# Term-by-term ordering of the split-precision matmuls in the Strassen up and down products

A Trainium2 kernel in Tile, reviewed for correctness before it was run.

## The reference

~~~python
import jax, jax.numpy as jnp
from jax import lax
import numpy as np
D_MODEL = 1024
BATCH = 1
SEQ = 512
DEPTH = 2
HEAD_DIM = 64
FOX_HEADS = 8
NSA_HEADS = 8
NSA_KV_HEADS = 2
NSA_GROUP = NSA_HEADS // NSA_KV_HEADS
CMP_BLOCK = 32
CMP_STRIDE = 16
CMP_HIDDEN = 4 * HEAD_DIM
SEL_BLOCK = 64
SEL_TOPK = 16
WINDOW = 512
Q_BLOCK = 128
ROPE_THETA = 500000.0
ROPE_DIM = HEAD_DIM // 4
D_FF = 4 * D_MODEL
RMS_EPS = 1e-6
FORGET_BIAS_INIT = 3.0
FORCE_SCORE = 1e6
NEG_BIG = -1e30
FOX_W = FOX_HEADS * HEAD_DIM
NSA_W = NSA_HEADS * HEAD_DIM
KV_W = NSA_KV_HEADS * HEAD_DIM
SPLITS = (FOX_W, FOX_W, FOX_W, FOX_HEADS, NSA_W, 6 * KV_W, 3 * NSA_HEADS, D_MODEL, D_MODEL)
D_IN = sum(SPLITS)
kernel_name = 'hybrid_fox_nsa_block'
def rmsnorm(x, g):
    xf = x.astype(jnp.float32)
    y = xf * lax.rsqrt(jnp.mean(xf * xf, axis=-1, keepdims=True) + RMS_EPS)
    return (y * g.astype(jnp.float32)).astype(x.dtype)
def partial_rope(t, pos):
    half = ROPE_DIM // 2
    inv = ROPE_THETA ** (-jnp.arange(half, dtype=jnp.float32) / half)
    ang = pos.astype(jnp.float32)[:, None] * inv[None, :]
    cos, sin = jnp.cos(ang), jnp.sin(ang)
    x1 = t[..., :half].astype(jnp.float32)
    x2 = t[..., half:ROPE_DIM].astype(jnp.float32)
    rot = jnp.concatenate([x1 * cos - x2 * sin, x2 * cos + x1 * sin], axis=-1)
    return jnp.concatenate([rot.astype(t.dtype), t[..., ROPE_DIM:]], axis=-1)
def to_heads(t, n):
    B, T, _ = t.shape
    return t.reshape(B, T, n, HEAD_DIM).transpose(0, 2, 1, 3)
def from_heads(o):
    B, H, T, dh = o.shape
    return o.transpose(0, 2, 1, 3).reshape(B, T, H * dh)
def n_cmp_blocks(T):
    return (T - CMP_BLOCK) // CMP_STRIDE + 1
def cmp_end_positions(T):
    return jnp.arange(n_cmp_blocks(T)) * CMP_STRIDE + CMP_BLOCK - 1
def cmp_to_sel_matrix(T):
    nc, n_sel = n_cmp_blocks(T), T // SEL_BLOCK
    cs = np.arange(nc) * CMP_STRIDE
    ce = cs + CMP_BLOCK
    ss = np.arange(n_sel) * SEL_BLOCK
    se = ss + SEL_BLOCK
    ov = np.clip(np.minimum(ce[:, None], se[None, :]) - np.maximum(cs[:, None], ss[None, :]), 0, None)
    return (ov / CMP_BLOCK).astype(np.float32)
def fox_attention(q, k, v, log_f):
    B, H, T, dh = q.shape
    c = jnp.cumsum(log_f, axis=-1)
    nb = T // Q_BLOCK
    qb = q.reshape(B, H, nb, Q_BLOCK, dh).transpose(2, 0, 1, 3, 4)
    cb = c.reshape(B, H, nb, Q_BLOCK).transpose(2, 0, 1, 3)
    kpos = jnp.arange(T)
    scale = HEAD_DIM ** -0.5
    def block(args):
        i, qi, ci = args
        qpos = i * Q_BLOCK + jnp.arange(Q_BLOCK)
        s = jnp.einsum('bhqd,bhkd->bhqk', qi, k, preferred_element_type=jnp.float32) * scale
        s = s + ci[..., :, None] - c[..., None, :]
        s = jnp.where(kpos[None, :] <= qpos[:, None], s, -jnp.inf)
        p = jax.nn.softmax(s, axis=-1)
        return jnp.einsum('bhqk,bhkd->bhqd', p.astype(v.dtype), v)
    out = lax.map(block, (jnp.arange(nb), qb, cb))
    return out.transpose(1, 2, 0, 3, 4).reshape(B, H, T, dh)
def compress_blocks(t, pos_emb, w1, b1, w2, b2):
    B, G, T, dh = t.shape
    nc = n_cmp_blocks(T)
    idx = np.arange(nc)[:, None] * CMP_STRIDE + np.arange(CMP_BLOCK)[None, :]
    blocks = t[:, :, idx, :] + pos_emb
    flat = blocks.reshape(B, G, nc, CMP_BLOCK * dh)
    return jax.nn.gelu(flat @ w1 + b1) @ w2 + b2
def nsa_attention(q, kc, vc, ks, vs, kw, vw):
    B, G, R, T, dh = q.shape
    n_sel = T // SEL_BLOCK
    top = min(SEL_TOPK, n_sel)
    nb = T // Q_BLOCK
    scale = HEAD_DIM ** -0.5
    cmp_end = cmp_end_positions(T)
    sel_map = jnp.asarray(cmp_to_sel_matrix(T))
    ks_blocks = ks.reshape(B, G, n_sel, SEL_BLOCK, dh)
    vs_blocks = vs.reshape(B, G, n_sel, SEL_BLOCK, dh)
    pad = ((0, 0), (0, 0), (WINDOW, 0), (0, 0))
    kw_pad = jnp.pad(kw, pad)
    vw_pad = jnp.pad(vw, pad)
    gather = jax.vmap(jax.vmap(lambda blocks, ix: blocks[ix]))
    qb = q.reshape(B, G, R, nb, Q_BLOCK, dh).transpose(3, 0, 1, 2, 4, 5)
    sel_ids = jnp.arange(n_sel)
    blk_start = sel_ids * SEL_BLOCK
    def block(args):
        i, qi = args
        q0 = i * Q_BLOCK
        qpos = q0 + jnp.arange(Q_BLOCK)
        s = jnp.einsum('bgrqd,bgnd->bgrqn', qi, kc, preferred_element_type=jnp.float32) * scale
        valid_c = cmp_end[None, :] <= qpos[:, None]
        p_c = jax.nn.softmax(jnp.where(valid_c, s, NEG_BIG), axis=-1) * valid_c
        o_c = jnp.einsum('bgrqn,bgnd->bgrqd', p_c.astype(vc.dtype), vc)
        imp = jnp.einsum('bgrqn,ns->bgqs', p_c, sel_map)
        future = blk_start[None, :] > qpos[:, None]
        forced = (sel_ids[None, :] == (qpos // SEL_BLOCK)[:, None]) | (sel_ids[None, :] == 0)
        imp = jnp.where(future, -1.0, jnp.where(forced, FORCE_SCORE, imp))
        _, idx = lax.top_k(imp, top)
        kg = gather(ks_blocks, idx).reshape(B, G, Q_BLOCK, top * SEL_BLOCK, dh)
        vg = gather(vs_blocks, idx).reshape(B, G, Q_BLOCK, top * SEL_BLOCK, dh)
        kpos = (idx[..., None] * SEL_BLOCK + jnp.arange(SEL_BLOCK)).reshape(B, G, Q_BLOCK, top * SEL_BLOCK)
        valid_s = kpos <= qpos[None, None, :, None]
        s = jnp.einsum('bgrqd,bgqkd->bgrqk', qi, kg, preferred_element_type=jnp.float32) * scale
        p_s = jax.nn.softmax(jnp.where(valid_s[:, :, None], s, -jnp.inf), axis=-1)
        o_s = jnp.einsum('bgrqk,bgqkd->bgrqd', p_s.astype(vg.dtype), vg)
        kwin = lax.dynamic_slice_in_dim(kw_pad, q0, WINDOW + Q_BLOCK, axis=2)
        vwin = lax.dynamic_slice_in_dim(vw_pad, q0, WINDOW + Q_BLOCK, axis=2)
        kpos_w = q0 - WINDOW + jnp.arange(WINDOW + Q_BLOCK)
        diff = qpos[:, None] - kpos_w[None, :]
        valid_w = (kpos_w[None, :] >= 0) & (diff >= 0) & (diff < WINDOW)
        s = jnp.einsum('bgrqd,bgkd->bgrqk', qi, kwin, preferred_element_type=jnp.float32) * scale
        p_w = jax.nn.softmax(jnp.where(valid_w, s, -jnp.inf), axis=-1)
        o_w = jnp.einsum('bgrqk,bgkd->bgrqd', p_w.astype(vwin.dtype), vwin)
        return o_c, o_s, o_w
    o_c, o_s, o_w = lax.map(block, (jnp.arange(nb), qb))
    unblock = lambda o: o.transpose(1, 2, 3, 0, 4, 5).reshape(B, G, R, T, dh)
    return unblock(o_c), unblock(o_s), unblock(o_w)
def hybrid_layer(x, norm_mix, w_in, b_forget, cmp_pos, cmp_w1, cmp_b1, cmp_w2, cmp_b2,
                 w_o_fox, w_o_nsa, w_out, norm_mlp, w_up, w_down):
    B, T, _ = x.shape
    h = rmsnorm(x, norm_mix)
    proj = h @ w_in
    q_a, k_a, v_a, f_a, q_b, kv_b, g_b, gate_a, gate_b = jnp.split(
        proj, np.cumsum(SPLITS)[:-1].tolist(), axis=-1)
    log_f = jax.nn.log_sigmoid((f_a + b_forget).astype(jnp.float32)).transpose(0, 2, 1)
    o_a = fox_attention(to_heads(q_a, FOX_HEADS), to_heads(k_a, FOX_HEADS), to_heads(v_a, FOX_HEADS), log_f)
    y_a = from_heads(o_a) @ w_o_fox
    pos = jnp.arange(T)
    q_n = partial_rope(to_heads(q_b, NSA_HEADS), pos).reshape(B, NSA_KV_HEADS, NSA_GROUP, T, HEAD_DIM)
    kc, vc, ks, vs, kw, vw = [to_heads(t, NSA_KV_HEADS) for t in jnp.split(kv_b, 6, axis=-1)]
    kc = compress_blocks(kc, cmp_pos[0], cmp_w1[0], cmp_b1[0], cmp_w2[0], cmp_b2[0])
    kc = partial_rope(kc, cmp_end_positions(T))
    vc = compress_blocks(vc, cmp_pos[1], cmp_w1[1], cmp_b1[1], cmp_w2[1], cmp_b2[1])
    ks = partial_rope(ks, pos)
    kw = partial_rope(kw, pos)
    o_c, o_s, o_w = nsa_attention(q_n, kc, vc, ks, vs, kw, vw)
    g = jax.nn.sigmoid(g_b).reshape(B, T, NSA_HEADS, 3).transpose(0, 2, 1, 3)
    g = g.reshape(B, NSA_KV_HEADS, NSA_GROUP, T, 3)
    o_n = g[..., 0:1] * o_c + g[..., 1:2] * o_s + g[..., 2:3] * o_w
    y_b = from_heads(o_n.reshape(B, NSA_HEADS, T, HEAD_DIM)) @ w_o_nsa
    mixed = jax.nn.sigmoid(gate_a) * y_a + jax.nn.sigmoid(gate_b) * y_b
    x = x + mixed @ w_out
    h = rmsnorm(x, norm_mlp)
    return x + jnp.square(jax.nn.relu(h @ w_up)) @ w_down
def setup_inputs(seed: int = 0) -> dict:
    key = jax.random.key(seed)
    ks = jax.random.split(key, 17)
    f32 = jnp.float32
    nrm = lambda k, shape, fan_in: jax.random.normal(k, shape, f32) * fan_in ** -0.5
    return {
        'x': jax.random.normal(ks[0], (BATCH, SEQ, D_MODEL), f32),
        'norm_mix': 1.0 + 0.02 * jax.random.normal(ks[1], (DEPTH, D_MODEL), f32),
        'w_in': nrm(ks[2], (DEPTH, D_MODEL, D_IN), D_MODEL),
        'b_forget': FORGET_BIAS_INIT + 0.1 * jax.random.normal(ks[3], (DEPTH, FOX_HEADS), f32),
        'cmp_pos': 0.02 * jax.random.normal(ks[4], (DEPTH, 2, CMP_BLOCK, HEAD_DIM), f32),
        'cmp_w1': nrm(ks[5], (DEPTH, 2, CMP_BLOCK * HEAD_DIM, CMP_HIDDEN), CMP_BLOCK * HEAD_DIM),
        'cmp_b1': 0.02 * jax.random.normal(ks[6], (DEPTH, 2, CMP_HIDDEN), f32),
        'cmp_w2': nrm(ks[7], (DEPTH, 2, CMP_HIDDEN, HEAD_DIM), CMP_HIDDEN),
        'cmp_b2': 0.02 * jax.random.normal(ks[8], (DEPTH, 2, HEAD_DIM), f32),
        'w_o_fox': nrm(ks[9], (DEPTH, FOX_W, D_MODEL), FOX_W),
        'w_o_nsa': nrm(ks[10], (DEPTH, NSA_W, D_MODEL), NSA_W),
        'w_out': nrm(ks[11], (DEPTH, D_MODEL, D_MODEL), D_MODEL),
        'norm_mlp': 1.0 + 0.02 * jax.random.normal(ks[12], (DEPTH, D_MODEL), f32),
        'w_up': nrm(ks[13], (DEPTH, D_MODEL, D_FF), D_MODEL),
        'w_down': 0.5 * nrm(ks[14], (DEPTH, D_FF, D_MODEL), D_FF),
        'norm_final': 1.0 + 0.02 * jax.random.normal(ks[15], (D_MODEL,), f32),
    }
def reference(x, norm_mix, w_in, b_forget, cmp_pos, cmp_w1, cmp_b1, cmp_w2, cmp_b2,
              w_o_fox, w_o_nsa, w_out, norm_mlp, w_up, w_down, norm_final):
    for l in range(DEPTH):
        x = hybrid_layer(x, norm_mix[l], w_in[l], b_forget[l], cmp_pos[l], cmp_w1[l], cmp_b1[l],
                         cmp_w2[l], cmp_b2[l], w_o_fox[l], w_o_nsa[l], w_out[l],
                         norm_mlp[l], w_up[l], w_down[l])
    return rmsnorm(x, norm_final)
_drawn_inputs = setup_inputs
def setup_inputs(seed=0):
    import zlib
    import numpy as np
    out = dict(_drawn_inputs(seed))
    spreads = {}
    factors = {'norm_mix': 6.233,
     'b_forget': 3.511,
     'cmp_pos': 8.0,
     'cmp_b1': 8.0,
     'cmp_b2': 7.141,
     'norm_mlp': 3.565,
     'norm_final': 2.855}
    for name, (base, spread) in spreads.items():
        noise = np.random.default_rng([zlib.crc32(name.encode()), seed]).standard_normal(out[name].shape)
        drawn = base * np.exp(spread * noise) if base else spread * noise
        out[name] = __import__('jax').numpy.asarray(drawn.astype(out[name].dtype))
    for name, factor in factors.items():
        out[name] = (out[name] * factor).astype(out[name].dtype)
    return out
~~~

## The kernel before

This version passed the check below.

Parts that the change does not touch are left out, as marked.

~~~python
from collections import deque
from contextlib import ExitStack
import numpy as np
import concourse.bacc as bacc
import concourse.bass as bass
import concourse.tile as tile
from concourse import mybir
from concourse.bass_utils import run_bass_kernel_spmd
F32 = mybir.dt.float32
F32R = mybir.dt.float32r
AF = mybir.ActivationFunctionType
OP = mybir.AluOpType
AX = mybir.AxisListType
L = 2
D = 1024
T = 512
KT = D // 128
NB = T // 128
HD = 64
NEG = -1e30
BIG = 3.0e38
SWAP = [8, 9, 10, 11, 12, 13, 14, 15, 0, 1, 2, 3, 4, 5, 6, 7] + list(range(16, 32))
C_QA, C_KA, C_VA, C_F, C_QB = 0, 512, 1024, 1536, 1544
C_KC, C_VC, C_KS, C_VS, C_KW, C_VW = (2056 + 128 * i for i in range(6))
C_G, C_GA, C_GB = 2824, 2848, 3872
COLS = dict(b1=4, b2k=1, pos_k=16, pos_v=16, w2k=256, w2v=128, bf=8, b2v=64)
OFF, N_SMALL = {}, 0
# ... lines 28 to 30 left out
CONST = dict(ident=128, tri=128, mask=512, cmask=128, rowv=4, ccmp=64, scmp=64)
COFF, N_CONST = {}, 0
# ... lines 33 to 66 left out
def layout(a):
# ... lines 68 to 70 left out
    for l in range(L):
# ... lines 72 to 96 left out
        s["b2k"] = np.tile(a["cmp_b2"][l, 0], 2)[:, None]
# ... lines 98 to 120 left out
class Body:
    def __init__(self, ctx, tc, nc, a):
        self.tc, self.nc, self.a = tc, nc, a
        P = lambda name, bufs, **kw: ctx.enter_context(tc.tile_pool(name=name, bufs=bufs, **kw))
# ... lines 125 to 128 left out
    BUFS = dict(raw=2, wh=2, wl=2, u2=8, o2=8, va=4, t2=12, kd=2, kk=1, zz=4, pt=10, long=2, q2=3, vn=1, e=2, cp=2, a4=1, tmp=3,
                hl=2, r=1, crs=1, zc=4, tt=1, tf=1, small=1, cc=1, s4=6, big=1, g4=2)
    TINY = dict(s4=(4, 12), sm=(4, 8), g4=(4, 2), s16=(16, 2), s32=(32, 5), z=(32, 1), th=(96, 1), gates=(96, 1))
    def t(self, tag, shape, dt=F32, name=None):
# ... lines 133 to 140 left out
        if tag in ("tmp", "small") and n < T:
            v = self.sb.tile([128, T], dt, name=name or tag, tag=tag, bufs=self.BUFS[tag])[:, :n]
# ... lines 143 to 150 left out
        return self.sb.tile(shape, dt, name=name or tag, tag=tag, bufs=bufs)
    LOCAL = "kd", "kk", "q2", "vn", "hl", "zz", "pt", "t2", "zc", "tt"
    part = "a0"
    def p(self, tag):
# ... lines 155 to 159 left out
        return self.ps.tile([128, 512], F32, name="ps_" + tag, tag=tag, bufs=2)
# ... lines 161 to 194 left out
    raws = deque()
    def gemm(self, ps, w, k0, xs, ks=8, start=True, stop=True):
        h, lo = w
        mm = self.nc.tensor.matmul
# ... lines 199 to 208 left out
    LEAD = 1
    def block(self, src, xs, done, tag="mm"):
        w = self.weights(src)
        ps = self.p(tag)
# ... lines 213 to 217 left out
    def make_u(self, x, g, k):
# ... lines 219 to 222 left out
        return h, lo
    def sumsq(self, x, acc, last=False, behind=None):
        nc = self.nc
        n = x.shape[-1]
# ... lines 227 to 243 left out
    def rstd(self, acc, tags=("O", "O"), wait=iter(()), exp=True, copy=True, R=None):
# ... lines 245 to 247 left out
        for i, t in enumerate(acc):
            for b in range(n):
                nc.tensor.matmul(ps[:, 2 * b:2 * b + 2], t[:, b * 128:(b + 1) * 128], self.ones2,
                                 start=i == 0 and b == 0, stop=i == len(acc) - 1, skip_group_check=True)
        v, s, y, z = (self.t("s4", [128, NB], name=k)[:, :n] for k in "vsyz")
        nc.vector.tensor_scalar(v, ps[:, 0:2 * n:2], 1.0 / D, 1e-6, op0=OP.mult, op1=OP.add)
        if not copy:
            for _ in range(3):
                nc.tensor.matmul(ps[:, 128:256], v[:, :1].to_broadcast([128, 128]), self.ident, start=True, stop=True)
        nc.scalar.activation(s, v, AF.Sqrt)
        if exp:
# ... lines 259 to 267 left out
        for ps in rows:
            for b in range(n):
                nc.tensor.matmul(ps[:, b * 128:(b + 1) * 128], rc[:, b:b + 1].to_broadcast([128, 128]), self.ident,
                                 start=True, stop=True)
        if R is None:
            R = self.t("r", [128, T], name="R")[:, :128 * n]
        nc.scalar.copy(R, ps)
        return (R, rc) if copy else (rows[0], R)
    def token_proj(self, srcs, n, banks, u):
        mm = self.nc.tensor.matmul
        for c in range(4):
            first = len(srcs[c]) == 2
            parts = []
            for j in range(2):
                x = None
                if len(u) <= 2 * c + j:
                    x = self.first_u(u, 2 * c + j)
                if x is not None and not first:
                    self.acc = self.sumsq(x, self.acc, True)
                if first:
                    h, lo = self.weights(srcs[c][j], n)
                    parts.append((h[:, :n], lo[:, :n]))
                    self.acc = self.sumsq(x, self.acc, True, behind=h)
            if not first:
                h, lo = self.weights(srcs[c][0], 2 * n)
                if n == 512 and c == 1:
                    self.setup(len(srcs[0]) == 2)
                parts = [(h[:, j * n:(j + 1) * n], lo[:, j * n:(j + 1) * n]) for j in range(2)]
            for j in range(2):
                uh, ul = u[2 * c + j]
                h, lo = parts[j]
                first, last = c == 0 and j == 0, c == 3 and j == 1
                for b in range(NB):
                    s = slice(b * 128, (b + 1) * 128)
                    mm(banks[b][:, :n], uh[:, s], h, start=first, stop=False)
                    mm(banks[b][:, :n], uh[:, s], lo, start=False, stop=False)
                    mm(banks[b][:, :n], ul[:, s], h, start=False, stop=last)
                if j == 0:
                    self.ahead()
# ... lines 307 to 326 left out
    def k_pair(self, x, kd=None):
        hl = self.hilo(x, 1.0)
        if kd is None:
            t = self.t("kd", [128, 2, 2, T], F32R)
            kd = [t[:, 0], t[:, 1]]
# ... lines 332 to 335 left out
        return kd
    def q_pair(self, x, fox=False, keep=None):
        hl = self.hilo(x, 0.125)
        if keep is not None:
            keep.append(hl)
        q2 = self.t("q2", [128, 2, T], F32R)
# ... lines 342 to 347 left out
        qx = self.two("o2", "qx")
        for e, t in enumerate(qx):
            if self.late:
                self.nc.gpsimd.tensor_copy(t[64:128, :1], self.rc[64:128, :1])
# ... lines 352 to 355 left out
    def scores(self, u):
        nc = self.nc
        q, k = u["q"](), u["k"]()
        E = self.t("e", [128, 1536], name="E")
        sm = self.t("s4", [128, NB], name="sm")
        u["E"] = []
        for i in range(NB):
# ... lines 363 to 365 left out
            qs = q[:, i * 128:(i + 1) * 128]
            nc.tensor.matmul(ps[:, :w], qs, k[:, 0, :w], start=True, stop=False)
            if "qx" in u:
                qs = u["qx"]()[:, i * 128:(i + 1) * 128]
            nc.tensor.matmul(ps[:, :w], qs, k[:, 1, :w], start=False, stop=True)
            e = E[:, 64 * i * (i + 1):64 * (i + 1) * (i + 2)]
            mx = self.t("s4", [128, 1], name="mx")
# ... lines 373 to 383 left out
    def transposes(self, u):
        nc = self.nc
        E = u["E"]
        u["pt"] = []
        for g in range(3):
            ps = self.p("PT")
            todo = self.PT_BLOCKS[g]
            for j, (i, b) in enumerate(todo):
                nc.tensor.transpose(ps[:, j * 128:(j + 1) * 128], E[i][:, b * 128:(b + 1) * 128], self.ident)
            n = 128 * len(todo)
            h, lo = (self.t("t2", [128, T], F32R, name=k) for k in ("pth", "ptl"))
# ... lines 395 to 398 left out
    def values(self, u):
        nc = self.nc
        O = self.p("O")
        pt = u["pt"]
        for b, g, o, n in ((0, 0, 0, 512), (1, 1, 0, 384), (2, 2, 0, 256), (3, 2, 256, 128)):
            for f in range(2):
                nc.tensor.matmul(O[:, T - n:], u["v"](b), pt[g][f][:, o:o + n], start=b == 0 and f == 0,
                                 stop=b == 3 and f == 1)
            yield
        u["after"](O)
    def out_half(self, O, o, e):
        nc = self.nc
        t = self.t("tmp", [128, T])
        s, f = slice(64 * e, 64 * e + 64), slice(64 * (1 - e), 64 * (1 - e) + 64)
        nc.scalar.copy(t[s], O[f])
        nc.vector.tensor_add(o[s], O[s], t[s])
# ... lines 415 to 444 left out
    def pair_scores(self, u):
        nc = self.nc
        q, kk, br, e, other = u["q"](), u["kk"](), u["br"], u["e"], u["other"]
        E = self.t("e", [128, 1536], name="E")
# ... lines 449 to 457 left out
        for i in range(br, NB):
# ... lines 459 to 461 left out
            for f in range(2):
                if i == 0:
                    nc.tensor.matmul(ps[:, :256].rearrange("p (b c) -> p b c", b=2), qs, kk[:, :, f, :128],
                                     start=f == 0, stop=f == 1)
                else:
                    nc.tensor.matmul(ps[:, :n], qs, kk[:, br, f, :n], start=f == 0, stop=f == 1)
            if i == 0:
                soft(u, ps[:, :128], E[:, :128], 0)
# ... lines 470 to 479 left out
    PT_BLOCKS = ([(0, 0), (1, 0), (2, 0), (3, 0)], [(1, 1), (2, 1), (3, 1)], [(2, 2), (3, 2), (3, 3)])
    def pair_transposes(self, u):
        nc = self.nc
        e = u["e"]
        if e == 0:
            u["pt"] = []
        for g, todo in enumerate(self.PT_BLOCKS):
            n = 128 * len(todo)
            ps = self.p("PT")
            for j, (i, b) in enumerate(todo):
                nc.tensor.transpose(ps[:, j * 128:(j + 1) * 128], u["E"][i][:, b * 128:(b + 1) * 128], self.ident)
            if e == 0:
                u["pt"].append([self.t("pt", [128, 2, T], F32R, name=k) for k in ("pth", "ptl")])
# ... lines 493 to 498 left out
    def pair_values(self, u):
# ... lines 500 to 507 left out
        O = O[0]
        for k, (b, g, c, bank, q) in enumerate([(0, 0, 0, 0, 0), (0, 0, 256, 1, 0), (1, 1, 0, 0, 128), (1, 1, 128, 1, 0),
                                                (2, 2, 0, 1, 0), (3, 2, 256, 1, 128)]):
            v = u["v"](b)
            for f in range(2):
                nc.tensor.matmul(O[:, bank, :, q:], v, pt[g][f][:, :, c:c + 256 - q],
                                 start=br == 0 and b == 0 and f == 0, stop=False)
            if k % 2:
                yield
        if br == 1:
            u["after"](O)
    def compress(self, kc, vc, small, l):
        nc, a = self.nc, self.a
        A = []
# ... lines 522 to 537 left out
        def load(c):
            for i, raw in enumerate(self.two("o2", "w1", F32) if c < 8 else ()):
                nc.sync.dma_start(raw, a["w1"][l, i, c].rearrange("p j m -> p (j m)"))
                loaded.append(raw)
        load(0)
        load(1)
        for c in range(0, 8, 2):
# ... lines 545 to 549 left out
            for j in range(4):
                jj = 2 * c + j
                for i in range(2):
                    nc.tensor.matmul(hp[64 * i:64 * i + 64, :256], A[i][jj // 8][:, jj % 8],
                                     w[j // 2 * 2 + i][:, j % 2 * 256:(j % 2 + 1) * 256],
                                     start=jj == 0, stop=jj == 15)
# ... lines 556 to 561 left out
        for c in range(2):
            nc.tensor.transpose(pt[:, c * 128:(c + 1) * 128], h[:, c * 128:(c + 1) * 128], self.ident)
        bias = self.t("s4", [128, 4], name="bias")
        nc.vector.tensor_add(bias, pt[:, 31:256:64], small[:, OFF["b1"]:OFF["b1"] + 4])
# ... lines 566 to 573 left out
        G = self.t("tmp", [128, 4, 64], name="G")
        nc.vector.scalar_tensor_tensor(G, x3, 1.0, g, op0=OP.add, op1=OP.mult)
        G = G.rearrange("p (c i) n -> p c i n", c=2)
# ... lines 577 to 583 left out
        for c in range(2):
            nc.tensor.matmul(ps[:, :64], w2k[:, c * 128:(c + 1) * 128], G[:, c, 0], start=c == 0, stop=c == 1)
        pv = ps[:, 128:]
        for hk in range(2):
            for c in range(2):
                nc.tensor.matmul(pv[:, hk * 64:hk * 64 + 64],
                                 Gv[:, c, hk].rearrange("p r n -> p (r n)"),
                                 w2v[:, c * 64:(c + 1) * 64], start=c == 0, stop=c == 1)
# ... lines 592 to 599 left out
        for e in range(2):
            s = slice(64 * e, 64 * e + 64)
            z = self.kcz[s, :, :, 64 + 32 * e:96 + 32 * e]
            nc.scalar.copy(z[:, :, 0], k2[s])
# ... lines 604 to 608 left out
        for k in range(4):
            s = slice(32 * k, 32 * k + 32)
            z = self.vz[s, :, k % 2]
            nc.scalar.copy(z[:, :, :64], v[s])
            nc.vector.tensor_sub(z[:, :, 64:], v[s], z[:, :, :64].bitcast(F32))
    def cmp_probs(self, hk, hl):
        nc = self.nc
        sc = self.p("S")
        for p in range(2):
            k = self.kcz[:, hk, :, 64 - 64 * p:192 - 64 * p]
            for i, (f, e) in enumerate(((0, 0), (0, 1), (1, 0))):
                nc.tensor.matmul(sc, k[:, f], hl[2 * hk + p][:, e], start=p == 0 and i == 0, stop=p == 1 and i == 2)
        s = self.t("tmp", [128, T])
        nc.scalar.copy(s, sc)
        pt = self.p("PT")
        for b in range(NB):
            sl = slice(b * 128, (b + 1) * 128)
            nc.tensor.transpose(pt[:, sl], s[:, sl], self.ident)
        x = self.t("tmp", [128, T])
        cm = self.const("cmask").rearrange("p (b n) -> p b n", b=NB)[:, :, None, :].to_broadcast([128, NB, 4, 32])
# ... lines 629 to 642 left out
        for b in range(NB):
            sl = slice(b * 128, (b + 1) * 128)
            nc.tensor.transpose(pt[:, sl], x[:, sl], self.ident)
        self.pc[hk] = self.two("cp", "cp")
        for f, c in enumerate(self.pc[hk]):
            s, o = (slice(64 * e, 64 * e + 64) for e in (f, 1 - f))
            nc.scalar.copy(c[s], pt[s])
            nc.vector.tensor_sub(c[o], pt[s], c[s].bitcast(F32))
# ... lines 651 to 691 left out
    def forget_sums(self, ps):
        nc, p = self.nc, self.log_f
        for b in range(NB):
            lg = p[:, b * 8:(b + 1) * 8]
            s = slice(b * 128, (b + 1) * 128)
            for k in range(b):
                nc.tensor.matmul(ps[:8, s], p[:, k * 8:(k + 1) * 8], self.ones2[:, :1].to_broadcast([128, 128]), start=k == 0, stop=False)
            nc.tensor.matmul(ps[:8, s], lg, self.const("tri"), start=b == 0, stop=True)
        nc.scalar.copy(self.CC[0:8], ps[:8])
        nc.vector.tensor_sub(self.CC[32:40], ps[:8], self.CC[0:8].bitcast(F32))
# ... lines 702 to 704 left out
    def turn_tag(self):
        self.turn += 1
        return ("mm", "S", "PT", "O")[self.turn % 4]
    turn = -1
    def order(self, l):
        a = self.a
        flat = lambda ap: ap.rearrange("p k c -> p (k c)")
        wb = [flat(a["wb"][l, i]) for i in range(32)]
        for c in range(4):
            s = a["wva"][l, c]
            if l == 0 and c == 0:
                yield from ((s[:, j], 512) for j in range(2))
            else:
# ... lines 718 to 733 left out
    def layer(self, l, u):
# ... lines 735 to 747 left out
        small = self.small
        g2 = [self.p(t) for t in ("mm", "mm", "O", "O")]
        g = self.token_proj([[a["wg2"][l, c].rearrange("p j m -> p (j m)")] for c in range(4)], 288, g2, u)
        VF = []
# ... lines 752 to 759 left out
        VN = self.t("vn", [128, NB, 4, 128], F32R)
# ... lines 761 to 784 left out
        st, hl = {}, []
        def proj(i, key, fn, tag="mm"):
            def done(ps):
                st[key] = fn(ps)
            return self.block(wb[i], u, done, tag)
        def fox_unit(h):
            p, e = divmod(h, 2)
            un = dict(q=lambda: st["qa", p][0][:, e], qx=lambda: st["qa", p][1][e], k=lambda: st["ka", p][e],
                      ready=lambda: ("qa", p) in st and ("ka", p) in st,
                      v=lambda b: VF[b][:, h])
            def after(O):
                if e == 0:
# ... lines 797 to 802 left out
            return un
        def fox_proj(p, tags=("mm", "mm")):
            yield from proj(2 * p, ("ka", p), lambda ps: self.k_pair(self.scaled(ps)), tags[0])
            def queries(ps):
                q = self.q_pair(self.scaled(ps), True)
                if p == 0:
                    self.forget_sums(ps)
                return q
            yield from proj(2 * p + 1, ("qa", p), queries, tags[1])
            for e, k in enumerate(st["ka", p]):
                h = 2 * p + e
                nc.sync.dma_start(k[64:66, 1].bitcast(F32), self.CC[h:h + 33:32].bitcast(F32))
        def qproj(p):
            return proj(12 + p, ("qb", p), lambda ps: self.q_pair(self.roped(ps), keep=hl))
        def cmp_gen(hk):
            yield from self.cmp_probs(hk, hl)
        def fill1():
# ... lines 820 to 822 left out
            c = self.compress(st["kc"], st["vc"], small, l)
            rest = chain(fox_proj(2), fox_proj(3), proj(10, "ks", lambda ps: self.k_pair(self.roped(ps), kd=[t[:, 0] for t in KK])),
                         proj(11, "kw", lambda ps: self.k_pair(self.roped(ps), kd=[t[:, 1] for t in KK])), qproj(0))
            yield from alternate(c, rest)
            yield from qproj(1)
        self.pc = {}
        KK = self.t("kk", [128, 2, 2, 2, T], F32R)
        KK = [KK[:, 0], KK[:, 1]]
        run(fox_proj(0, ("PT", "PT")))
        self.attend([fox_unit(h) for h in range(8)], fill1(), self.FOX_FILL)
        MA = [self.t("va", [128, 2, T], name="ma") for _ in range(4)]
        ya = [st["oa", p] for p in range(4)]
        def nsa_pair(p):
            hk = p // 2
            O = [None]
            def after(O):
                for e in range(2):
                    for bank in range(2):
                        nc.tensor.matmul(O[:, bank, e], self.vz[:, hk, e],
                                         self.pc[hk][p % 2][:, bank * 256:(bank + 1) * 256], start=False, stop=e == 1)
                o = self.t("zz", [128, T], name="o")
                half = lambda x: x.rearrange("p (b c) -> p b c", b=2)
                for e in range(2):
                    s, f = slice(64 * e, 64 * e + 64), slice(64 * (1 - e), 64 * (1 - e) + 64)
                    t = self.t("tmp", [128, T])
                    nc.scalar.copy(half(t[s]), O[f, :, e])
                    nc.vector.tensor_add(half(o[s]), O[s, :, e], half(t[s]))
                st["ob", p] = self.out_pair(o)
            ready = (lambda: ("qb", p) in st and "ks" in st and "kw" in st, lambda: hk in self.pc)
            def unit(br, e):
                return dict(br=br, e=e, p=p, hk=hk, O=O, after=after, ready=ready[br], kk=lambda: KK[hk],
                            q=lambda: st["qb", p][:, e], v=lambda b: VN[:, b, 2 * br + hk],
                            gate=lambda: gt[:, :, 1 + br, 2 * p + e],
                            steps=(self.pair_scores, self.pair_transposes, self.pair_values))
            u = [unit(br, e) for br in range(2) for e in range(2)]
# ... lines 858 to 860 left out
        def half(kind, m, w):
            xs = ya if kind == 0 else yb
            ps = self.p("mm")
            yield from self.gemm(ps, w, 4 * (m % 2), xs, ks=4)
            st["y"] = ps
        def gate_tanh(ps, s=None):
            s = self.t("tmp", [128, T], name="gate") if s is None else s
            nc.vector.tensor_mul(s, ps, R)
            nc.scalar.activation(s, s, AF.Tanh, scale=0.5)
# ... lines 870 to 878 left out
        def fill2():
# ... lines 880 to 887 left out
            for m in range(8):
                if m % 2 == 0:
                    t = self.two("o2", "gate", F32)
                yield from proj(24 + m, ("gb", m), lambda ps: gate_tanh(ps, t[m % 2]))
        self.e0 = self.tiny[:, 680:1192].rearrange("p (a b) -> p a b", a=4)
        self.attend([u for p in range(4) for u in nsa_pair(p)], fill2(), self.NSA_FILL)
# ... lines 894 to 901 left out
        for m in range(8):
            if m % 2 == 0:
                w = self.weights(a["wo"][l, 1, m // 2].rearrange("p i c -> p (i c)"))
            if m == 0:
                first = [self.p(tag) for tag in ("mm", "S")]
                for k, ks in ((0, 3), (3, 1)):
                    for i, ps in enumerate(first):
                        run(self.gemm(ps, w, 4 * i + k, yb[k:], ks=ks, start=k == 0, stop=k == 3))
            if m < 2:
# ... lines 911 to 935 left out
    PLAIN = 8
    def mlp(self, l, x, u, acc, gm):
        nc, a = self.nc, self.a
        self.part = f"m{l}"
        R = None
# ... lines 941 to 954 left out
        def downs():
            for c in range(6):
                for m in range(8):
                    if m % 2 == 0:
                        w = self.weights(a["wd2"][l, c, m // 2])
                    yield lambda: run(down(c, m, w))
        S = Strassen(self, l, x, gm)
        D = downs()
        raws = [None] * 16
        g0 = self.PLAIN // 2
        S.load(g0)
        S.load(g0 + 1, third=False)
        for j in range(self.PLAIN):
            ps = self.bank()
            w = self.weights(a["wup"][l, j].rearrange("p k c -> p (k c)"))
            run(self.gemm(ps, w, 0, u))
            if R is None and j == 0:
                pend.append(ps)
                continue
            if R is None:
                R, _ = self.rstd(acc, (self.turn_tag(), self.turn_tag()))
# ... lines 976 to 1007 left out
    def out(self, x, f, acc, wait):
        nc, a = self.nc, self.a
        n = T // 2
        tags = [self.turn_tag() for _ in range(2 + f)]
        R, r = self.rstd(acc, tags, wait=wait, exp=False, copy=f == 0)
        def write():
            for k, w in ((0, 1), (6, 1), (1, 2), (7, 1), (3, 2), (5, 1)):
                y = self.t("t2", [128, 2, n], name="y")[:, :w]
                for j in range(w):
                    pool = f and k > 5
                    (nc.gpsimd if pool else nc.vector).tensor_tensor(
                        y[:, j], x[k + j][:, f * n:(f + 1) * n], r if pool else R, op=OP.mult)
                    if j + 1 < w:
                        yield
                (nc.scalar if f and k > 5 else nc.sync).dma_start(a["yT"][f, :, k:k + w], y)
                yield
        return write()
    FOX_FILL = 1.8
    NSA_FILL = 0.95
    WARM = 10
# ... lines 1028 to 1036 left out
    def go(self):
# ... lines 1038 to 1043 left out
        self.tiny = self.sb.tile([128, 1744], F32, name="tiny", tag="tiny", bufs=1)
# ... lines 1045 to 1047 left out
        self.O = self.ps.tile([128, 2, 512], F32, name="ps_O", tag="O", bufs=1)
# ... lines 1049 to 1053 left out
        for _ in range(self.WARM):
            nc.tensor.matmul(ps[:, :128], ones, ones, start=True, stop=True)
        warm = self.t("s4", [128, 1], name="warm")
        nc.scalar.activation(warm, ones[:, :1], AF.Exp)
        self.xs = [self.dp.tile([128, T], F32, name=f"xs{k}") for k in range(KT)]
# ... lines 1059 to 1064 left out
        for l in range(L):
            u = self.layer(l, u)
            self.x_src = self.xs
class Strassen:
    def __init__(self, body, l, x, gm):
# ... lines 1070 to 1072 left out
    PARTS = [("a11", 0), ("a12", 0), ("a11", 1), ("a12", 1), ("s2", 0), ("s2", 1), ("s3", 0), ("s3", 1),
             ("a22", 0), ("a22", 1)]
    LATE = [("s1", 0), ("s1", 1), ("s4", 0), ("s4", 1)]
# ... lines 1076 to 1082 left out
    def operands(self, n):
        b, nc = self.b, self.nc
        plan = self.plan()
        for k, g in plan[self.made:self.made + n]:
# ... lines 1087 to 1090 left out
            if k == "s2":
                nc.vector.tensor_tensor(a11, s1, a11, op=OP.add)
            h, lo = b.two("u2", "d")
            nc.scalar.copy(h, src[k])
            nc.vector.tensor_tensor(lo, src[k], h.bitcast(F32), op=OP.subtract)
            self.ops[k, g] = h, lo
            if g > 17 and k == "a11":
                nc.scalar.copy(s3[:, :1], self.x[1][:, :1])
                nc.vector.tensor_tensor(s3, a11, s1, op=OP.add)
            if g > 17 and k == "a12":
                nc.vector.tensor_tensor(s1, s1, r2[:, 512:], op=OP.add)
            if k == "s2":
                nc.gpsimd.dma_start(a12, a11, accum_op=OP.add)
            yield
    def combine(self, p):
        b, V = self.b, self.nc.vector
        v = self.c[p].rearrange("p a c -> p (a c)").rearrange("p (k c) -> p k c", c=256)
        t = b.t("tf" if p % 2 else "zz", [128, 4, 256], name="tf")
        V.tensor_tensor(t[:, 0:3:2], v[:, 0:4:3], v[:, 1:2].to_broadcast([128, 2, 256]), op=OP.subtract)
        for i, j, k in ((1, 0, 3), (3, 1, 2)):
            V.scalar_tensor_tensor(t[:, i], t[:, j], -1.0, v[:, k], op0=OP.mult, op1=OP.subtract)
        o = b.t(("tt", "kd", "long", "long")[p], [128, 4, 2, 256], F32R, name="tt")
        self.nc.scalar.copy(o[:, :, 0], t)
        V.tensor_tensor(o[:, :, 1], t, o[:, :, 0].bitcast(F32), op=OP.subtract)
        self.t.append(o)
    def down(self, acts):
        b, nc, x, l = self.b, self.nc, self.x, self.l
        V = nc.vector
        last = l + 1 == L
        lo, hi = slice(0, 256), slice(256, 512)
        half = lambda i, s: [(h[:, s], r[:, s]) for h, r in acts[i::2]]
        xs = dict(a11=half(0, lo), a12=half(1, lo), s4=half(1, hi))
        bank, u = {}, [None] * KT
        acc = [[], []] if last else []
        def side(k):
            if k not in xs:
                i = dict(s1=0, s2=1, s3=2, a22=3)[k]
                xs[k] = [(t[:, i, 0], t[:, i, 1]) for t in self.t]
            return xs[k]
        def product(k, g, onto=None):
            for _ in self.operands(1):
                pass
            ps = b.bank()[:, :256] if onto is None else onto
            w, r = self.ops.pop((k, g))
            mm = lambda o, *z, **kw: nc.tensor.matmul(o, *z, skip_group_check=True, **kw)
            for p, (xh, xl) in enumerate(side(k)):
                c = slice(p * 128, (p + 1) * 128)
                mm(ps, w[:, c], xh, start=onto is None and p == 0, stop=False)
                mm(ps, w[:, c], xl, start=False, stop=False)
                mm(ps, r[:, c], xh, start=False, stop=p == 3)
                if p % 2:
                    yield
            return ps
        def first(g):
            m = {}
            x1, x2 = ({h: x[2 * h - 32 + i] for h in (g, g + 1)} for i in (1, 0))
            for h in (g, g + 1):
                m[h] = yield from product("a11", h)
                V.tensor_tensor(x1[h][:, lo], x1[h][:, lo], m[h], op=OP.add)
            for h in (g, g + 1):
                ps = yield from product("a12", h)
                V.tensor_tensor(x1[h][:, lo], x1[h][:, lo], ps, op=OP.add)
            for h in (g, g + 1):
                yield from product("s2", h, m[h])
                V.tensor_tensor(x1[h][:, hi], x1[h][:, hi], m[h], op=OP.add)
            for k, s in (("s3", hi), ("a22", lo)):
                for h in (g, g + 1):
                    yield from product(k, h, m[h])
                    V.tensor_tensor(x2[h][:, s], x2[h][:, s], m[h], op=OP.subtract)
                    if last and k == "a22":
                        finish(2 * h - 32, 0)
                        finish(2 * h - 31, 0)
        def second(todo):
            for k, h in todo:
                if k == "s1":
                    bank[h] = yield from product(k, h)
                    V.tensor_tensor(x[2 * h - 32][:, hi], x[2 * h - 32][:, hi], bank[h], op=OP.subtract)
                else:
                    yield from product(k, h, bank[h])
                    V.tensor_tensor(x[2 * h - 31][:, hi], x[2 * h - 31][:, hi], bank[h], op=OP.add)
                if last:
                    finish(2 * h - (32 if k == "s1" else 31), 1)
                else:
                    whole(2 * h - (32 if k == "s1" else 31))
        def finish(m, f):
            xm = x[m][:, f * 256:(f + 1) * 256]
            acc[f] = b.sumsq(xm, acc[f], "apart" if m > 5 - f else m > 4 - f)
            nc.scalar.activation(xm, xm, AF.Copy, scale=b.gain[:, 32 + m:33 + m])
        def whole(m):
            nonlocal acc
            acc = b.sumsq(x[m], acc, m == 7)
            u[m] = b.make_u(x[m], b.gain[:, 16 * l + 16:16 * l + 24], m)
            nc.scalar.dma_start(b.xs[m], x[m])
        self.load(18)
        self.load(19)
        if not last:
# ... lines 1187 to 1204 left out
    def prepare(self, R):
# ... lines 1206 to 1214 left out
        n11, b21 = ([k1[p][:, i] for p in range(4)] for i in range(2))
        self.xs = [n11, t1, t2, t4, t3, b21, [k22[p // 2][:, p % 2] for p in range(4)]]
        V, A = nc.vector, nc.scalar
        f = lambda ap: ap.bitcast(F32)
        def rest(o, x, sign=1.0):
            if sign == 1.0:
# ... lines 1221 to 1253 left out
    def source(self, g, i):
        a = self.b.a
        return (a["wup"][self.l, 2 * g + i] if g < 16 else a["wdn"][self.l, 2 * g + i - 32]).rearrange("p k c -> p (k c)")
    def load(self, g, third=True):
        b = self.b
        if g == 18:
# ... lines 1260 to 1265 left out
        elif g == 19:
            r2, r1 = (t.rearrange("p a c -> p (a c)") for t in self.rest[1:])
            s3 = self.rest[0][:, 1]
        elif g % 2:
            r2, r1, s3 = (b.t("va", [128, 1024], name="raw") for _ in range(3))
        else:
            r2, r1 = (b.t("e", [128, 1536], name="raw") for _ in range(2))
            s3 = r1[:, 1024:]
        r1, r2, s3 = self.raw[g] = r1[:, :1024], r2[:, :1024], s3[:, :512]
        if g > 17:
            self.nc.sync.dma_start(r1, self.source(g, 1))
            self.nc.sync.dma_start(r2, self.source(g, 0))
            return
        for i, t in enumerate((r2, r1)):
            self.nc.sync.dma_start(t, self.source(g, i))
            if t is r2:
                self.nc.gpsimd.dma_start(r2[:, :512], r2[:, 512:], accum_op=OP.add)
        if third:
            self.third(g)
    def third(self, g):
        b = self.b
        s3 = self.raw[g][2]
        self.nc.sync.dma_start(s3, self.source(g, 0)[:, :512])
        self.nc.gpsimd.dma_start(s3, self.raw[g][0][:, :512], accum_op=OP.add)
    def convert(self, g):
        if g == 16:
            yield from self.operands(7)
            return
        b, nc = self.b, self.nc
        r1, r2, s3 = self.raw.pop(g)
        a11, a12, s1, a22 = r1[:, :512], r1[:, 512:], r2[:, :512], r2[:, 512:]
        ops = self.ops[g] = []
        for i, src in enumerate((a11, s1, a11, a22, s3, a12, a12)):
            if i == 2:
                nc.vector.tensor_tensor(a11, s1, a11, op=OP.add)
            if i == 6:
                nc.vector.tensor_tensor(a12, a11, a12, op=OP.add)
            h, lo = b.two("u2", "s")
            nc.scalar.copy(h, src)
            nc.vector.tensor_tensor(lo, src, h.bitcast(F32), op=OP.subtract)
            ops.append((h, lo))
            yield
    def narrow(self, ps, g, i, new):
        h, lo = self.ops[g][i]
        mm = lambda o, *z, **kw: self.nc.tensor.matmul(o, *z, skip_group_check=True, **kw)
        for p in range(4):
            c = slice(p * 128, (p + 1) * 128)
            x = self.xs[i][p]
            mm(ps, h[:, c], x[:, 0], start=new and p == 0, stop=False)
            mm(ps, h[:, c], x[:, 1], start=False, stop=False)
            mm(ps, lo[:, c], x[:, 0], start=False, stop=p == 3)
    def product(self, ps, g, i, new):
        h, lo = self.ops[g][i]
        for p in range(4):
            c = slice(p * 128, (p + 1) * 128)
            x = self.xs[i][p]
            mm = lambda o, w, x, **kw: self.nc.tensor.matmul(o, w, x, skip_group_check=True, **kw)
            mm(ps, h[:, c], x.rearrange("p a c -> p (a c)"), start=new and p == 0, stop=False)
            mm(ps[:, :256], lo[:, c], x[:, 0], start=False, stop=p == 3)
    def unit(self, g, D, n, acts):
        b, nc = self.b, self.nc
        V, A = nc.vector, nc.scalar
        conv = self.convert(g + 1)
        places = iter({1: (1,), 2: (0, 1), 3: (0, 1, 2), 4: (0, 1, 2, 3)}.get(n, ()))
        place = [next(places, None)]
        here = iter(range(4))
        def between():
            if next(here) == place[0]:
                place[0] = next(places, None)
                next(D)()
        slim = g > 13
        def product(i, onto=None):
            ps = (b.bank()[:, :256] if slim else b.bank()) if onto is None else onto
            (self.narrow if slim else self.product)(ps, g, i, onto is None)
            return ps
        tag = "kd" if g > 13 else "o2"
        if slim:
            m = product(0)
            z = b.t("zc", [128, 2, 512], name="z")
            lo, hi = slice(0, 256), slice(256, 512)
            A.copy(z[:, 1, lo], m)
            next(conv, None)
            p5 = product(1)
            A.copy(z[:, 0, hi], p5)
            next(conv, None)
            between()
            product(2, m)
            A.activation(z[:, 1, hi], m, AF.Copy, scale=-1.0)
            next(conv, None)
            p4 = product(3)
            A.copy(z[:, 0, lo], p4)
            next(conv, None)
            between()
            product(4, m)
            v = z[:, 0].rearrange("p (k c) -> p k c", k=2)
            V.tensor_tensor(v, v, m[:, None, :].to_broadcast([128, 2, 256]), op=OP.add)
            self.act(z[:, 0], acts, tag)
            next(conv, None)
            p2 = product(5)
            V.tensor_tensor(z[:, 1, lo], p2, z[:, 1, lo], op=OP.subtract)
            next(conv, None)
            between()
            product(6, p5)
            V.tensor_tensor(z[:, 1, hi], z[:, 1, hi], p5, op=OP.subtract)
# ... lines 1370 to 1439 left out
def build(arrays):
    nc = bacc.Bacc("TRN2", target_bir_lowering=False, num_devices=1, dynamic_dma_scratch_size=1024)
    a = {k: nc.dram_tensor(k, v.shape, mybir.dt.from_np(v.dtype), kind="ExternalInput").ap()
         for k, v in arrays.items()}
    a["yT"] = nc.dram_tensor("yT", (2, 128, KT, T // 2), F32, kind="ExternalOutput").ap()
    with tile.TileContext(nc, auto_bufs=True) as tc, ExitStack() as ctx:
        Body(ctx, tc, nc, a).go()
    return nc
# ... lines 1448 to 1454 left out
~~~

## The change

Each Strassen product sums three partial products over four 128-row slices: high weight by high activation, high weight by low activation, and low weight by high activation. The change issues these term by term across all four slices instead of finishing one slice at a time, so the low weight part is needed only in the last third of the product. TensorE can then start once ScalarE has copied the high part, while VectorE is still subtracting to form the low part. The generator used by the down projection keeps two yields per product, so interleaving with other work stays the same.

~~~diff
--- before.py
+++ after.py
@@ -1132,14 +1132,12 @@
                 pass
             ps = b.bank()[:, :256] if onto is None else onto
             w, r = self.ops.pop((k, g))
             mm = lambda o, *z, **kw: nc.tensor.matmul(o, *z, skip_group_check=True, **kw)
-            for p, (xh, xl) in enumerate(side(k)):
-                c = slice(p * 128, (p + 1) * 128)
-                mm(ps, w[:, c], xh, start=onto is None and p == 0, stop=False)
-                mm(ps, w[:, c], xl, start=False, stop=False)
-                mm(ps, r[:, c], xh, start=False, stop=p == 3)
-                if p % 2:
+            for i, (a, f) in enumerate(((w, 0), (w, 1), (r, 0))):
+                for p, x in enumerate(side(k)):
+                    mm(ps, a[:, p * 128:(p + 1) * 128], x[f], start=onto is None and i + p == 0, stop=i == 2 and p == 3)
+                if i:
                     yield
             return ps
         def first(g):
             m = {}
@@ -1307,22 +1305,19 @@
             yield
     def narrow(self, ps, g, i, new):
         h, lo = self.ops[g][i]
         mm = lambda o, *z, **kw: self.nc.tensor.matmul(o, *z, skip_group_check=True, **kw)
-        for p in range(4):
-            c = slice(p * 128, (p + 1) * 128)
-            x = self.xs[i][p]
-            mm(ps, h[:, c], x[:, 0], start=new and p == 0, stop=False)
-            mm(ps, h[:, c], x[:, 1], start=False, stop=False)
-            mm(ps, lo[:, c], x[:, 0], start=False, stop=p == 3)
+        for k, (w, f) in enumerate(((h, 0), (h, 1), (lo, 0))):
+            for p, x in enumerate(self.xs[i]):
+                mm(ps, w[:, p * 128:(p + 1) * 128], x[:, f], start=new and k + p == 0, stop=k == 2 and p == 3)
     def product(self, ps, g, i, new):
         h, lo = self.ops[g][i]
-        for p in range(4):
-            c = slice(p * 128, (p + 1) * 128)
-            x = self.xs[i][p]
-            mm = lambda o, w, x, **kw: self.nc.tensor.matmul(o, w, x, skip_group_check=True, **kw)
-            mm(ps, h[:, c], x.rearrange("p a c -> p (a c)"), start=new and p == 0, stop=False)
-            mm(ps[:, :256], lo[:, c], x[:, 0], start=False, stop=p == 3)
+        mm = lambda o, *z, **kw: self.nc.tensor.matmul(o, *z, skip_group_check=True, **kw)
+        c = [slice(p * 128, (p + 1) * 128) for p in range(4)]
+        for p, x in enumerate(self.xs[i]):
+            mm(ps, h[:, c[p]], x.rearrange("p a c -> p (a c)"), start=new and p == 0, stop=False)
+        for p, x in enumerate(self.xs[i]):
+            mm(ps[:, :256], lo[:, c[p]], x[:, 0], start=False, stop=p == 3)
     def unit(self, g, D, n, acts):
         b, nc = self.b, self.nc
         V, A = nc.vector, nc.scalar
         conv = self.convert(g + 1)
~~~

## The check

The check is the build for the chip, then a run in the instruction-level simulator with its race detector on. The run must end, and the outputs must be finite and agree with the reference within bounds. The ways it can end:

A. it passes
B. a data race: two accesses to the same memory (SBUF, PSUM or DRAM) that nothing orders, a PSUM bank conflict among them
C. a semaphore race: a wait that different increments can meet, or an increment or clear that is not ordered with a wait and can change what the wait sees
D. deadlock or hang: instructions wait on each other for ever, whether the build finds the cycle, the simulator stops, or the run times out
E. NaN or inf turns up in an output or on the way
F. wrong values: finite, but they differ from the reference by more than the check allows
G. a read of memory that was never written or still holds another tile's data, or an access out of bounds
H. the build refuses the kernel: no space, an operand or instruction that the hardware rules do not allow, or a check of the builder such as low-precision accumulation
I. the chip stops the program with an error

## The review, before the run

**Term coverage.** The old `down.product` issued `w·xh`, `w·xl` and `r·xh` for p = 0..3, which is 12 matmuls. The new loop over `((w, 0), (w, 1), (r, 0))` and `side(k)` issues the same 12. Entries of `side(k)` are `(high, low)` tuples, so `x[f]` picks the right half. In `narrow`, `x[:, f]` on `[128, 2, 256]` does the same. `product` keeps four 512-column matmuls and four 256-column ones. No term is lost or doubled.

**PSUM flags.** `start=onto is None and i + p == 0` parses as `onto is None and ((i + p) == 0)`, so it is true only for the first matmul of a fresh bank. `new and k + p == 0` behaves likewise. The Trainium skill's PSUM page says a starting matmul clears the written bits of the whole 2 KiB bank, so a second start would lose partial sums; there is none.

In `product` the starting matmul covers all 512 columns and sets their bits. The three later wide matmuls and the four on `ps[:, :256]` therefore accumulate. With `onto` given, no matmul starts, as before. Stop falls on the final matmul, and `skip_group_check=True` is kept.

**Reads of the bank.** Every VectorE or ScalarE read, such as `V.tensor_tensor(x1[h][:, lo], x1[h][:, lo], m[h], op=OP.add)`, is still traced after the whole product. The framework orders it against the last matmul. The next `onto` product is ordered after that read.

**Names.** `a`, `f`, `i` and `x` become locals of `down.product`. It used no outer `x`, and `first`, `second` and `whole` keep the `x` of `down`. In `narrow`, `k` and `w` do not clobber `i`, which is still needed for `self.xs[i]`.

**Repeated `side(k)`.** It is now evaluated three times, twice of them after a matmul loop and once after a yield. The result is cached in `xs[k]` on the first call, so a later change to `self.t` cannot alter it. The old code also took the full list at its first step, so all four combined tiles must already have been traced.

**Yields.** The old condition `if p % 2` yields at p = 1 and 3. The new `if i` yields at i = 1 and 2. Both give two per product, the last after the final matmul. The split is 8 + 4 matmuls instead of 6 + 6, so any consumer counting steps stays aligned.

**Slots and deadlock.** Activations of slices 0 and 1 are now read past the first yield, so their release can move later. The matmuls that finish the product need only `r`, `xh` and the open bank, all traced earlier. Nothing emitted in the yield window is needed to finish them. A tile waiting for that slot can be delayed but cannot close a cycle. `h` and `lo` come from the same `b.two("u2", …)` call and were both read in the old final slice too, so the 8 `u2` buffers turn over at the same product boundaries. Bank calls are unchanged in number and order.

**Least trusted place.** `enumerate(self.xs[i])` replaces `range(4)`. A list longer than four would slice beyond the weights in `narrow` and index past the four slices of `c` in `product`. `n11`, `b21` and the `k22` list are visibly four long. `t1`..`t4` are built in elided lines, but they were indexed as `self.xs[i][p]` with a 3-D tile as element, so they are sequences of per-slice operands. The contraction has four slices, so a length of four is the natural reading.

**Numerics.** Only the fp32 summation order changes. The small corrections are added after the large sums, which moves results by rounding. Block selection cannot flip: 512/64 gives 8 blocks and `top = min(16, 8)` takes them all.

**Other checks.** No new buffer, DMA, dtype or shape appears, so space, uninitialised reads and operand rules are as before.

Chances: A 0.92, B 0.01, C 0.01, D 0.02, E 0.005, F 0.015, G 0.01, H 0.005, I 0.005.

Forecast: A

## The result

The version passed the check. It also gave the right result on a Trainium2 chip.

## Which parts matter

Each of these was run through the same check:

- the change without its part at lines 1136 to 1141 (from `for p, (xh, xl) in enumerate(side(k)):`) of the kernel before: passed the check
- the change without its part at lines 1311 to 1324 (from `for p in range(4):`) of the kernel before: passed the check

## Why

The change reorders the matmuls inside three product helpers. It adds no tile, DMA or engine, so the first things to check are that the same terms reach the same bank, that one clear opens each group, and that every reader comes after the last term.

**Terms.** In `down.product` the loop over `((w, 0), (w, 1), (r, 0))` and four entries of `side(k)` gives 3 × 4 = 12 matmuls, the same pairs as before. `narrow` gives the same 12 with `x[:, f]`. `product` gives 4 wide and 4 narrow ones, as before.

**The opening clear.** By the Trainium skill's PSUM page, a starting matmul clears the written bits of its whole bank over the quadrants it writes. The group therefore needs exactly one start, issued first. `start=new and k + p == 0` is true only at k = 0, p = 0. `start=onto is None and i + p == 0` is the same test in the generator, and with `onto` given there is none.

The likely slip is to carry over the old `p == 0` alone. In `narrow`, when `new` is true, that would start again at each of the three terms. Each start would discard what stood there, leaving only the `lo` times high sum: finite and wrong (not run).

**Loop names.** `narrow` uses `self.xs[i]` inside the new outer loop, so that loop must not be called `i`; it is called `k`. Had it been `i`, the three terms would have read the first three operand sets in place of the one asked for, again finite and wrong (not run). In `down.product` the situation is mirrored: `k` is the argument of `side(k)`, so the outer loop is called `i`.

**Repeated `side(k)`.** The call is now made once per term, the third time after a yield. `if k not in xs:` fills the entry on the first call, so later calls return the same list and entries added to `self.t` meanwhile cannot change it.

**Yields.** `if i:` yields after the second and third terms, that is after 8 and 12 matmuls. The old code yielded after 6 and 12. There are still two per product, and the last still follows the final matmul. Readers such as `V.tensor_tensor(x1[h][:, hi], x1[h][:, hi], m[h], op=OP.add)` come after `yield from product(...)`, so they are traced after all 12. The framework then orders them against the bank's writes.

**Slots.** The high weight half is now last read by matmul 8 of 12 instead of 11. The high activations of slices 0 and 1 are read after the first yield. In the helper shown, the remaining matmuls need only operands obtained before that yield, so resuming the generator asks for no new slot.

**Numerics.** Only the order of fp32 additions changes. The check accepted the outputs, and the chip result was right.

**What the runs show.** Undoing the `down.product` part alone passes, and undoing the `narrow` and `product` part alone passes. Neither part needs the other.

**Not settled.** No timing is shown, so whether TensorE waits less is open. The lines that build `t1` to `t4` are left out. That each holds four entries is inferred from the old `self.xs[i][p]` with `range(4)` and from the pass.

## On a chip

Here the result states that the version also gave the right result on a Trainium2 chip, so the values are not left open for that run. The Trainium skill's PSUM page says that a chip keeps written bits from earlier kernels; the code's single start on each fresh bank keeps the products from depending on them. Nothing shown gives the speed on the chip.

## The review in hindsight

The forecast was right. The step that decided it was the pair of counts: 12 matmuls before and after, and one start per fresh bank, with `i + p == 0` and `k + p == 0` read for precedence. The check of names (`k` and `w` "do not clobber `i`") and of the cache in `xs[k]` closed two more places where a reordered loop can go wrong.

One point can be put more finely: the review says the `u2` buffers "turn over at the same product boundaries". That holds as written: high and low are the two halves of one `u2` tile, and the final matmul still reads the low half. The high half's last read stays inside the same product but moves earlier, from matmul 11 to matmul 8 of 12 in `narrow` and `down.product`, and from 7 to 4 of 8 in `product`. That releases nothing earlier, since the two halves share one tile, so the conclusion stands.

The place it trusted least, the length of `self.xs[i]`, depends on elided lines. The passing check and the right chip result are consistent with its reading.

## What to carry to other kernels

When an accumulation loop is reordered, list the matmuls before and after, and confirm that within each group the start flag is true only for the first one issued into a fresh bank. The flag's condition must exclude every later matmul of the group, which takes both loop indices in `narrow` and `down.product`, because a second start clears the written bits of the whole bank for the quadrants it writes. Check also that new loop names do not hide a name still used inside, and that a generator keeps its number of yields with the last one after the final matmul.
